# A change to a kernel

A Trainium2 kernel in raw Bass. Each change is traced through the code before it is run; then its result is given, and at the end why.

## The inputs

From the reference program:

~~~python
D_MODEL = 1024
BATCH = 1
SEQ = 512
DEPTH = 2
HEAD_DIM = 64
NSA_HEADS = 8
NSA_KV_GROUPS = 2
NSA_HPG = NSA_HEADS // NSA_KV_GROUPS
CMP_LEN = 32
CMP_STRIDE = 16
CMP_HIDDEN = 256
SEL_BLOCK = 64
SEL_TOPK = 16
WINDOW = 512
NSA_QBLOCK = 64
FORCE_BONUS = 1e4
GLA_HEADS = 4
GLA_DK = 32
GLA_DV = 64
GLA_RANK = 16
GLA_TAU = 16.0
GLA_CHUNK = 64
SG_GROUPS = 4
SG_CH = 64
SG_CHUNK = 128
NSA_W = NSA_HEADS * HEAD_DIM
GLA_W = GLA_HEADS * GLA_DV
SG_W = SG_GROUPS * SG_CH
D_MIX = NSA_W + GLA_W + SG_W
KV_W = NSA_KV_GROUPS * HEAD_DIM
IN_SIZES = (NSA_W, KV_W, KV_W, KV_W, KV_W, KV_W, KV_W, NSA_HEADS * 3,
            GLA_HEADS * GLA_DK, GLA_HEADS * GLA_DK, GLA_W, GLA_RANK, GLA_W, 2 * SG_W)
D_IN = sum(IN_SIZES)
D_FF = -(-8 * D_MODEL // (3 * 256)) * 256
ROPE_THETA = 10000.0
NORM_EPS = 1e-6
DEPTH_2 = 1
GRID_W = 64
CTX_LEN = 256
Q_BLOCK = 128
DIFF_HEADS = 4
DIFF_V_DIM = 2 * HEAD_DIM
DIFF_WIDTH = DIFF_HEADS * DIFF_V_DIM
GQA_Q_HEADS = 8
GQA_KV_HEADS = 2
def setup_inputs(seed=0):
    out = dict(first_inputs(seed))
    for name, value in second_inputs(seed + 1).items():
        if name != "x":
            out[name + "_2"] = value
    return out
def setup_inputs(seed=0):
    import zlib
    import numpy as np
    out = dict(_drawn_inputs(seed))
    spreads = {}
    factors = {'attn_norm': 4.719,
     'cmp_pos_k': 8.0,
     'cmp_pos_v': 3.573,
     'gla_b_up': 5.949,
     'gla_norm': 8.0,
     'sg_ln_g': 8.0,
     'sg_ln_b': 8.0,
     'ffn_norm': 4.953,
     'final_norm': 2.759,
     'b_mod_2': 6.382,
     'norm1_g_2': 8.0,
     'norm2_g_2': 8.0,
     'diff_lq1_2': 8.0,
     'diff_lk1_2': 8.0,
     'diff_lq2_2': 5.757,
     'diff_lk2_2': 3.771,
     'diff_subln_g_2': 8.0,
     'gqa_q_norm_g_2': 8.0,
     'gqa_k_norm_g_2': 8.0,
     'peer_wq_2': 3.835,
     'peer_subkeys_2': 3.808,
     'peer_u_2': 4.279,
     'peer_v_2': 3.805,
     'final_norm_g_2': 2.838}
    for name, (base, spread) in spreads.items():
        noise = np.random.default_rng([zlib.crc32(name.encode()), seed]).standard_normal(out[name].shape)
        drawn = base * np.exp(spread * noise) if base else spread * noise
        out[name] = __import__('jax').numpy.asarray(drawn.astype(out[name].dtype))
    for name, factor in factors.items():
        out[name] = (out[name] * factor).astype(out[name].dtype)
    return out
~~~

## The kernel

This version passes the check below. Parts that the changes do not touch are left out, as marked.

~~~python
import itertools
from contextlib import ExitStack
import numpy as np
import concourse.bass as bass
from concourse import mybir
F32 = mybir.dt.float32
F32R = mybir.dt.float32r
BF16 = mybir.dt.bfloat16
U32 = mybir.dt.uint32
ALU = mybir.AluOpType
ACT = mybir.ActivationFunctionType
AX_X = mybir.AxisListType.X
# ... lines 13 to 15 left out
S = 512
# ... lines 17 to 22 left out
NC_BLK = (S - 32) // 16 + 1
# ... lines 24 to 44 left out
class Sems:
    def __init__(self, nc, ctx):
        self.nc, self.ctx = nc, ctx
# ... lines 48 to 89 left out
def rmsnorm(nc, C, src, gain, dst, n=S, shift=None, kt=KT, store=None):
    with ExitStack() as ctx:
# ... lines 92 to 113 left out
        def _(dve):
# ... lines 115 to 117 left out
            for k in range(kt):
# ... lines 119 to 121 left out
                if shift is not None:
# ... lines 123 to 126 left out
        def _(sp):
            if store is not None:
                for k in range(kt):
                    sp.wait_ge(done if shift is not None else scaled, k + 1)
# ... lines 131 to 198 left out
def project_tokens(nc, C, weight, width, tiles, x_high, x_low, dst):
    with ExitStack() as ctx:
# ... lines 201 to 209 left out
        half = width // 2
# ... lines 211 to 219 left out
        def _(pe):
            for t in range(tiles):
                for c in range(2):
# ... lines 223 to 225 left out
                    cols = slice(c * half, (c + 1) * half)
                    for k in range(KT):
                        if at == 0:
                            pe.wait_ge(low_done, k + 1)
                        nc.tensor.matmul(acc[:, at % 4, 0:half], x_high(k, t), w_high[:, k, cols], start=(k == 0), stop=False)
                        nc.tensor.matmul(acc[:, at % 4, 0:half], x_high(k, t), w_low[:, k, cols], start=False, stop=False)
                        mm = nc.tensor.matmul(acc[:, at % 4, 0:half], x_low(k, t), w_high[:, k, cols], start=False,
# ... lines 233 to 235 left out
        def _(act):
# ... lines 237 to 239 left out
            for t in range(tiles):
                for c in range(2):
                    act.wait_ge(mm_done, 2 * t + c + 1)
                    nc.scalar.activation(out[:, t, c * half:(c + 1) * half], acc[:, (2 * t + c) % 4, 0:half],
# ... lines 244 to 250 left out
def project_add_split(nc, C, weight, kt, x_high, x_low, x, gate=None):
    with ExitStack() as ctx:
# ... lines 253 to 257 left out
        mm_done, added = sem.two("mm_done", 1), sem.two("added", 1)
# ... lines 259 to 266 left out
        def _(pe):
            def body(p, s):
                pe.wait_ge(added[s], p + 1)
# ... lines 270 to 282 left out
        def _(dve):
# ... lines 284 to 287 left out
            def add(p, s):
                dve.wait_ge(mm_done[s], p + 2)
                xt = x[:, 2 * p + s, :]
                g = 1.0 if gate is None else gate[:, bass.ds(2 * p + s, 1)]
                nc.vector.scalar_tensor_tensor(xt, acc[:, s, :], g, xt, ALU.mult, ALU.add).then_inc(added[s], 1)
# ... lines 293 to 373 left out
def rope(nc, C, src, dst, n, cos, sin, rot, cols=S, col0=0, head_gain=None):
    with ExitStack() as ctx:
# ... lines 376 to 384 left out
        x = zn if head_gain is not None else z
        ready, unit, first = (normed, 1, 2) if head_gain is not None else (landed, 16, 16)
        last = summed2 if cos is not None else normed
        fin = out if cos is not None else zn
# ... lines 389 to 395 left out
        def _(pe):
            def body(p, s):
                if head_gain is not None:
# ... lines 399 to 402 left out
                if cos is not None:
                    pe.wait_ge(sin_done[s], p + 1)
                    pe.wait_ge(ready[s], unit * p + first)
                    nc.tensor.matmul(turned[:, s, :cols], rot[:, :], x[:, s, :],
                                     start=True, stop=True).then_inc(turn_done[s], 1)
            paired(pe, n, body)
        @block.scalar
        def _(act):
            def body(p, s):
                if head_gain is not None:
                    act.wait_ge(landed[s], 16 * (p + 1))
                    nc.scalar.activation(sq[:, s, :], z[:, s, :], ACT.Square).then_inc(squared[s], 1)
                    act.wait_ge(summed[s], p + 1)
                    nc.scalar.activation(a[:, s, :], total[:, s, :cols], ACT.Sqrt, bias=C.eps[:, 0:1],
                                         scale=1.0 / HD).then_inc(rooted[s], 1)
                act.wait_ge(last[s], p + 2)
                act.dma_start(dst[bass.ds((2 * p + s) * P, P), col0:col0 + cols], fin[:, s, :]).then_inc(stored[s], 16)
            paired(act, n, body)
            for s in range(min(2, n)):
                act.wait_ge(stored[s], 16 * ((n + 1 - s) // 2) + 16)
        @block.vector
        def _(dve):
            def body(p, s):
                if head_gain is not None:
                    dve.wait_ge(rooted[s], p + 1)
                    nc.vector.reciprocal(b[:, s, :], a[:, s, :]).then_inc(inverted[s], 1)
                    dve.wait_ge(inverted[s], p + 2)
                    if cos is None:
                        dve.wait_ge(stored[s], 16 * p + 16)
                    nc.vector.scalar_tensor_tensor(zn[:, s, :], z[:, s, :], head_gain, b[:, s, :], ALU.mult,
                                                   ALU.mult).then_inc(normed[s], 1)
                    dve.wait_ge(normed[s], p + 2)
                else:
                    dve.wait_ge(landed[s], 16 * (p + 1))
                if cos is not None:
                    nc.vector.tensor_tensor(a[:, s, :], x[:, s, :], cos[:, :], ALU.mult).then_inc(cos_done[s], 1)
                    dve.wait_ge(turn_done[s], p + 1)
                    nc.vector.tensor_tensor(b[:, s, :], turned[:, s, :cols], sin[:, :], ALU.mult).then_inc(sin_done[s], 1)
                    dve.wait_ge(cos_done[s], p + 1)
                    dve.wait_ge(sin_done[s], p + 2)
                    dve.wait_ge(stored[s], 16 * p + 16)
# ... lines 444 to 450 stand in the diff
        self.pad = keys + keys % 2
        self.kw = [min(P, keys - j * P) for j in range(self.kt)]
        self.q0 = [j * P if kind == "causal" else 0 for j in range(self.kt)]
        if kind == "small":
            self.pieces = [("small", None)]
        elif kind == "causal":
            self.pieces = [("row", t) for t in range(ST)]
        else:
            self.pieces = [("row", 0), ("row", 1), ("tails", 0), ("row", 2), ("row", 3), ("tails", 2)]
    def blocks(self, t):
        return t + 1 if self.kind == "causal" else self.kt
def running(counts):
    return [0] + list(itertools.accumulate(counts))
def warm_up(nc, C, bank):
    for _ in range(WARM):
        nc.tensor.matmul(bank[:, :], C.ident_r[:, :], C.ident_r[:, :].unsqueeze(1).to_broadcast([P, S // P, P]),
                         start=True, stop=True)
def attention(nc, C, items, q_src, k_src, v_src, n_q, n_k, n_v, keypad, dv, out, gates=None, own_mask=None, lam=None,
              subln=None):
    N = len(items)
    wide = dv == P
    HALVES = 2 if wide else 1
    NT = ST // HALVES
    W = dv + 1
    KTM = max(x.kt for x in items)
    RING, LEAD = 4, 2
    piece0 = running([len(x.pieces) for x in items])
    block0 = running([x.kt for x in items])
# ... lines 479 to 485 stand in the diff
        sb = lambda shape, dt=F32: ctx.enter_context(sbuf(nc, shape, dt))
        q_in, k_in = sb([P, RING, S]), sb([P, RING, keypad])
        q_twice, q_low = sb([P, n_q, S], F32R), sb([HD + 1, n_q, S], F32R)
        k_both, k_one = sb([P, n_k, keypad], F32R), sb([HD + 1, n_k, keypad], F32R)
        v = sb([P, n_v, KTM, W])
        prob = sb([P, 2, KTM, S])
        rowmax, top = sb([P, 4, 2, ST]), sb([P, 4, ST])
        minus = sb([P, 4, ST], F32R)
        floor, rden, factor = sb([P, 2, ST]), sb([P, 2, ST]), sb([P, 2, ST])
        part = sb([P, 2, NT, dv])
        if wide:
            gain, squares = sb([P, P]), sb([P, ST, P])
            ssq, root, rms = sb([P, N // 2, ST]), sb([P, N // 2, ST]), sb([P, N // 2, ST])
        scores = ctx.enter_context(psum(nc, [P, 2, S], F32))
        shifted = ctx.enter_context(psum(nc, [P, 2, S], F32))
        summed = ctx.enter_context(psum(nc, [P, 3, S], F32))
        if not wide:
            sums_sb = sb([W, 2, S])
        row = ctx.enter_context(psum(nc, [P, S], F32))
        q_landed, k_landed = [[sem.one(f"{n}_landed{r}") for r in range(RING)] for n in "qk"]
        v_landed = [sem.one(f"v_landed{r}") for r in range(n_v)]
        (q_high, q_lowered, k_high, k_lowered, scores_made, max_read, minus_made, row_made, row_placed, shifted_made,
         exp_read, pv_done, pv_half, ones_set, floored, inverted, factored, taken, added, top_made, gain_landed,
         squared, rooted, scaled, sums_copied, sums_turned) = [
            sem.one(x) for x in (
                "q_high", "q_lowered", "k_high", "k_lowered", "scores_made", "max_read", "minus_made", "row_made",
                "row_placed", "shifted_made", "exp_read", "pv_done", "pv_half", "ones_set", "floored", "inverted",
                "factored", "taken", "added", "top_made", "gain_landed", "squared", "rooted", "scaled", "sums_copied", "sums_turned")]
        block = ctx.enter_context(nc.Block())
        def result(i, u):
            tiles = slice(u * NT, (u + 1) * NT)
            at = (i // 2 if wide else items[i].q) * dv
            return out[:, tiles, at:at + dv]
        @block.sync
        def _(sp):
            for i in range(N):
                x = items[i]
                if x.first_k:
                    n, r = ks_by[i], ks_by[i] % RING
                    if n >= RING:
                        sp.wait_ge(k_lowered, n - RING + 1)
                    for half in range(2):
                        sp.dma_start(k_in[half * HD:(half + 1) * HD, r, 0:x.pad], k_src(x.k)).then_inc(k_landed[r], 16)
                if x.first_q:
# ... lines 530 to 532 left out
                    for half in range(2):
                        sp.dma_start(q_in[half * HD:(half + 1) * HD, r, :], q_src(x.q)).then_inc(q_landed[r], 16)
                if x.first_v:
                    at = v[0:x.keys, x.v, 0, 0:dv] if x.keys < P else v[:, x.v, 0:x.kt, 0:dv]
                    sp.dma_start(at, v_src(x.v)).then_inc(v_landed[x.v], 16)
                if i == 0 and wide:
                    sp.dma_start(gain[:, :], subln.to_broadcast([P, P])).then_inc(gain_landed, 16)
        @block.tensor
        def _(pe):
            def raw(i, n):
                x = items[i]
                kind, t = x.pieces[n]
                at = piece0[i] + n
                bank = at % 2
                if n == 0:
                    pe.wait_ge(q_high, qs_by[i] + x.first_q)
                    pe.wait_ge(k_high, ks_by[i] + x.first_k)
# ... lines 550 to 552 left out
                if kind == "small":
                    for t in range(ST):
                        nc.tensor.matmul(scores[:, bank, t * 32:t * 32 + x.pad], qt(t), k_one[0:HD, x.k, 0:x.pad],
                                         start=True, stop=True)
                        mm = nc.tensor.matmul(scores[:, bank, t * 32:t * 32 + x.keys], C.ident_b[:, :],
                                              own_mask[0][:, t, 0:x.keys], start=False, stop=True, skip_group_check=True)
                elif kind == "row":
                    n = (t + 1) * P if x.kind == "causal" else min(S, x.keys)
                    mm = nc.tensor.matmul(scores[:, bank, 0:n], qt(t), k_one[0:HD, x.k, 0:n], start=True, stop=True)
                    if x.kind == "causal":
                        mm = nc.tensor.matmul(scores[:, bank, n - P:n], C.ident_b[:, :], C.mask_q[:, :],
                                              start=False, stop=True, skip_group_check=True)
                else:
                    for u in range(2):
                        w = x.keys - S
                        mm = nc.tensor.matmul(scores[:, bank, u * w:(u + 1) * w], qt(t + u), k_one[0:HD, x.k, S:x.keys],
# ... lines 569 to 578 left out
            def shift(i, j):
                x = items[i]
                at = block0[i] + j
                if j == 0:
                    pe.wait_ge(row_placed, i + 1)
                    pe.wait_ge(q_lowered, qs_by[i] + x.first_q)
                    pe.wait_ge(k_lowered, ks_by[i] + x.first_k)
# ... lines 586 to 591 left out
                if x.kind == "causal":
                    mm = nc.tensor.matmul(shifted[:, at % 2, x.q0[j]:x.q0[j] + P], C.ident_b[:, :], C.mask_k[:, :],
                                          start=False, stop=True, skip_group_check=True)
                if x.kind == "small":
                    mm = nc.tensor.matmul(to, C.ident_b[0:x.keys, 0:x.keys], own_mask[1][0:x.keys, :],
                                          start=False, stop=True, skip_group_check=True)
                mm.then_inc(shifted_made, 1)
            def values(i, t):
                x = items[i]
                u, tt = t // NT, t % NT
                half = HALVES * i + u
                if t == 0 and x.first_v:
                    pe.wait_ge(v_landed[x.v], 16)
                if tt == 0 and half >= 3:
                    pe.wait_ge(taken, half - 2)
                pe.wait_ge(exp_read, block0[i] + x.blocks(t))
                for j in range(x.blocks(t)):
                    mm = nc.tensor.matmul(summed[:, half % 3, tt * W:(tt + 1) * W], prob[0:x.kw[j], i % 2, j, t * P:(t + 1) * P],
# ... lines 610 to 615 left out
            def sums(i, j):
                x = items[i]
                if j == 0:
                    if x.first_v:
# ... lines 620 to 636 left out
            for i in range(LEAD):
                for n in range(len(items[i].pieces)):
# ... lines 639 to 641 left out
            for i in range(N):
                x = items[i]
                ahead = [] if i + LEAD >= N else list(range(len(items[i + LEAD].pieces)))
                late = [] if i == 0 else list(range(ST if wide else items[i - 1].kt))
                for j in range(x.kt):
# ... lines 647 to 653 left out
                    for t in late[:-(-len(late) // left)]:
                        if wide:
# ... lines 656 to 659 left out
                if not wide and i >= 2:
                    turn_sums(i - 2)
            for t in range(ST if wide else items[-1].kt):
                if wide:
# ... lines 664 to 666 left out
            if not wide:
# ... lines 668 to 670 left out
        def _(dve):
# ... lines 672 to 675 left out
            def maxima(i):
                x = items[i]
                if i >= 4:
                    dve.wait_ge(minus_made, i - 3)
                for n, (kind, t) in enumerate(x.pieces):
                    at = piece0[i] + n
                    bank = at % 2
                    dve.wait_ge(scores_made, at + 1)
                    if kind == "small":
                        op = nc.vector.tensor_reduce(rowmax[:, i % 4, 0, :],
                                                     scores[:, bank, 0:ST * 32].rearrange("p (t n) -> p t n", n=32)
                                                     [:, :, 0:x.keys], AX_X, ALU.max)
                    elif kind == "row":
                        n = (t + 1) * P if x.kind == "causal" else min(S, x.keys)
                        op = nc.vector.tensor_reduce(rowmax[:, i % 4, 0, t:t + 1], scores[:, bank, 0:n], AX_X, ALU.max)
                    else:
                        op = nc.vector.tensor_reduce(rowmax[:, i % 4, 1, t:t + 2],
                                                     scores[:, bank, :].rearrange("p (u n) -> p u n", u=2), AX_X, ALU.max)
                    op.then_inc(max_read, 1)
                dve.wait_ge(max_read, piece0[i + 1])
                if i >= 4:
                    dve.wait_ge(row_made, i - 3)
                if x.kind == "full":
                    nc.vector.tensor_tensor(top[:, i % 4, :], rowmax[:, i % 4, 0, :], rowmax[:, i % 4, 1, :],
                                            ALU.max).then_inc(top_made, 1)
                    dve.wait_ge(top_made, i + 1)
                    most = top[:, i % 4, :]
                else:
                    most = rowmax[:, i % 4, 0, :]
                nc.vector.tensor_scalar(minus[:, i % 4, :], most, MAX_FLOOR, -1.0, ALU.max,
                                        ALU.mult).then_inc(minus_made, 1)
            def finish(i, u):
                x = items[i]
                half = HALVES * i + u
                w = half % 2
                if not wide:
                    dve.wait_ge(sums_turned, i + 1)
                elif u == HALVES - 1:
                    dve.wait_ge(pv_done, i + 1)
                else:
                    dve.wait_ge(pv_half, i + 1)
                got = summed[:, half % 3 if wide else 2, 0:NT * W].rearrange("p (t d) -> p t d", d=W)
                if half >= 2:
                    dve.wait_ge(taken, half - 1)
# ... lines 720 to 732 stand in the diff
                elif wide and i % 2:
                    nc.vector.tensor_scalar(factor[:, w, 0:NT], rden[:, w, 0:NT], lam[:, 0:1], None,
                                            ALU.mult).then_inc(factored, 1)
                    dve.wait_ge(factored, HALVES * (i // 2) + u + 1)
                    by = factor
                to = result(i, u)
                if adds_to(i):
                    n = adds_by[i] + u
                    if n >= 2:
                        dve.wait_ge(added, n - 1)
                    to = part[:, n % 2, :, :]
                nc.vector.tensor_tensor(to, got[:, :, 0:dv], by[:, w, 0:NT].unsqueeze(2).to_broadcast([P, NT, dv]),
                                        ALU.mult).then_inc(taken, 1)
            def square(h):
                d = out[:, :, h * P:(h + 1) * P]
                dve.wait_ge(added, 2 * h + 2)
                nc.vector.tensor_tensor(squares[:, :, :], d, d, ALU.mult).then_inc(squared, 1)
                dve.wait_ge(squared, 2 * h + 1)
                nc.vector.tensor_reduce(ssq[:, h, :], squares[:, :, :], AX_X, ALU.add).then_inc(squared, 1)
            for i in range(LEAD):
                maxima(i)
            for i in range(N):
                if i + LEAD < N:
                    maxima(i + LEAD)
                if wide and i:
                    for u in range(HALVES):
                        finish(i - 1, u)
                if not wide and i >= 2:
                    finish(i - 2, 0)
                if wide and i >= 3 and i % 2:
                    square((i - 3) // 2)
            if not wide:
                finish(N - 2, 0)
            for u in range(HALVES):
                finish(N - 1, u)
            if wide:
                square(N // 2 - 1)
                dve.wait_ge(rooted, 1)
                nc.vector.reciprocal(rms[:, :, :], root[:, :, :]).then_inc(scaled, 1)
                dve.wait_ge(scaled, 1)
# ... lines 773 to 783 left out
        def _(act):
            def heighten(i):
                x = items[i]
                if x.first_k:
# ... lines 788 to 791 left out
                if x.first_q:
# ... lines 793 to 795 left out
            def placed(i):
                act.wait_ge(row_made, i + 1)
                nc.scalar.activation(q_low[HD:HD + 1, items[i].q, :], row[0:1, :], ACT.Copy).then_inc(row_placed, 1)
# ... lines 799 to 802 left out
                nc.scalar.activation(sums_sb[:, i % 2, :], summed[0:W, i % 2, :], ACT.Copy).then_inc(sums_copied, 1)
            for i in range(min(LEAD + 1, N)):
                heighten(i)
            placed(0)
            for i in range(N):
                x = items[i]
                for j in range(x.kt):
                    if j == 0 and i >= 2:
                        act.wait_ge(pv_done, i - 1)
                    act.wait_ge(shifted_made, block0[i] + j + 1)
                    nc.scalar.activation(prob[0:x.kw[j], i % 2, j, x.q0[j]:S],
                                         shifted[0:x.kw[j], (block0[i] + j) % 2, x.q0[j]:S],
                                         ACT.Exp, scale=HD ** -0.5).then_inc(exp_read, 1)
                    if j == 0:
                        if i + 1 < N:
                            placed(i + 1)
                        if not wide and i >= 2:
                            copy_sums(i - 2)
                        if i + LEAD + 1 < N:
                            heighten(i + LEAD + 1)
            if not wide:
                copy_sums(N - 2)
                copy_sums(N - 1)
            if wide:
                act.wait_ge(squared, N)
                nc.scalar.activation(root[:, :, :], ssq[:, :, :], ACT.Sqrt, bias=C.eps[:, 0:1],
                                     scale=1 / P).then_inc(rooted, 1)
        @block.gpsimd
        def _(pool):
            def lower(i):
                x = items[i]
                if x.first_k:
                    n, r = ks_by[i], ks_by[i] % RING
                    pool.wait_ge(k_high, n + 1)
                    nc.gpsimd.tensor_tensor(k_both[0:HD, x.k, 0:x.pad], k_in[0:HD, r, 0:x.pad],
                                            k_one[0:HD, x.k, 0:x.pad].bitcast(F32), ALU.subtract).then_inc(k_lowered, 1)
                if x.first_q:
                    n, r = qs_by[i], qs_by[i] % RING
                    pool.wait_ge(q_high, n + 1)
                    nc.gpsimd.tensor_tensor(q_low[0:HD, x.q, :], q_in[0:HD, r, :], q_twice[0:HD, x.q, :].bitcast(F32),
                                            ALU.subtract).then_inc(q_lowered, 1)
# ... lines 844 to 851 stand in the diff
                lower(i)
            for i in range(N):
                if i + LEAD + 1 < N:
                    lower(i + LEAD + 1)
                if adds_to(i):
                    for u in range(HALVES):
                        add(i, u)
def turn_back(nc, C, src, count, dst):
    with ExitStack() as ctx:
        sem = Sems(nc, ctx)
        ps = ctx.enter_context(psum(nc, [P, 4, S], F32))
        turned, taken = sem.one("turned"), sem.one("taken")
        block = ctx.enter_context(nc.Block())
        @block.tensor
        def _(pe):
            for c in range(count):
                if c >= 4:
                    pe.wait_ge(taken, c - 3)
                for t in range(ST):
                    mm = nc.tensor.transpose(ps[:, c % 4, t * P:(t + 1) * P], src[:, t, c * P:(c + 1) * P], C.ident[:, :])
                mm.then_inc(turned, 1)
        @block.scalar
        def _(act):
            for c in range(count):
                act.wait_ge(turned, c + 1)
                nc.scalar.activation(dst[:, c, :], ps[:, c % 4, :], ACT.Copy).then_inc(taken, 1)
def cast_masks(nc, src_q, src_k, cmp_q, cmp_k):
    with ExitStack() as ctx:
        sem = Sems(nc, ctx)
        q, k = ctx.enter_context(sbuf(nc, [P, ST, 32], F32)), ctx.enter_context(sbuf(nc, [32, S], F32))
        landed, cast = sem.one("landed"), sem.one("cast")
        block = ctx.enter_context(nc.Block())
        @block.sync
        def _(sp):
            sp.dma_start(q[:, :, :], src_q).then_inc(landed, 16)
            sp.dma_start(k[:, :], src_k).then_inc(landed, 16)
        @block.vector
        def _(dve):
            dve.wait_ge(landed, 32)
            nc.vector.tensor_copy(cmp_q[:, :, :], q[:, :, :]).then_inc(cast, 1)
            nc.vector.tensor_copy(cmp_k[:, :], k[:, :]).then_inc(cast, 1)
def gates_and_rank(nc, C, weight, h, gates, rank_d):
    with ExitStack() as ctx:
# ... lines 895 to 919 left out
        def _(act):
# ... lines 921 to 924 left out
            nc.scalar.activation(gates[:, :, :], turned[:, :, :], ACT.Copy)
def compress(nc, C, zT, w1s, w1_landed, w2, pos, kc_d, vc_d):
    nb = NC_BLK
# ... lines 928 to 1016 left out
def spatial_gate(nc, C, zT, ztok, w_d, b_d, lng_d, lnb_d, mix):
    G = 4
    with ExitStack() as ctx:
# ... lines 1020 to 1051 left out
        def _(dve):
# ... lines 1053 to 1068 left out
            nc.vector.tensor_tensor(wm[:, :, :], w[:, :, :], C.causal[:, :].unsqueeze(1).to_broadcast([P, G, P]),
# ... lines 1070 to 1082 left out
def gla(nc, C, zT, ztok, rank_d, wup_d, bup_d, norm_d, mix):
    H, DK = 4, 32
    with ExitStack() as ctx:
# ... lines 1086 to 1114 left out
        def _(pe):
            pe.wait_ge(landed, 128)
            nc.tensor.matmul(acc[:, 0, :], wup[:, :], rank[:, :], start=True, stop=True).then_inc(z_mm, 1)
            for n, s in enumerate(levels):
# ... lines 1119 to 1168 left out
        def _(dve):
# ... lines 1170 to 1184 left out
            def make_factors(n, s):
# ... lines 1186 to 1193 left out
                half = s // 2
                bv = b[:, :].rearrange("p (n s) -> p n s", s=s)
                dv = diff[:, :].rearrange("p (n s) -> p n s", s=s)
                ref = bv[:, :, half - 1:half].to_broadcast([P, S // s, half])
                nc.vector.tensor_tensor(dv[:, :, half:s], bv[:, :, half:s], ref, ALU.subtract).then_inc(diffed, 1)
                nc.vector.tensor_tensor(dv[:, :, 0:half], ref, bv[:, :, 0:half], ALU.subtract).then_inc(diffed, 1)
# ... lines 1200 to 1336 left out
def peer_pick(nc, C, qT, keys, stream, ids, weights):
    T = TOPK
    with ExitStack() as ctx:
# ... lines 1340 to 1345 left out
        best, pos, half, halff = sb([P, ST, T]), sb([P, ST, T], U32), sb([P, 2, ST, T], U32), sb([P, 2, ST, T])
# ... lines 1347 to 1356 left out
        def _(sp):
            with sp.Fori(0, PH) as h:
                sp.wait_ge(mm_done, h + 1)
                for p in range(2):
                    sp.dma_start(q[:, p, :], qT[bass.ds((2 * h + p) * P, P), :]).then_inc(landed, 16)
                    sp.dma_start(kk[:, p, :], keys[2 * h + p]).then_inc(landed, 16)
# ... lines 1363 to 1383 left out
        def _(dve):
            with dve.Fori(0, PH) as h:
# ... lines 1386 to 1418 left out
                                            ALU.subtract))
                did(nc.vector.tensor_scalar(half[:, 0, :, :], pos[:, :, :], 4, None, ALU.logical_shift_right))
                did(nc.vector.tensor_scalar(half[:, 1, :, :], pos[:, :, :], T - 1, None, ALU.bitwise_and))
                after()
                did(nc.vector.tensor_copy(halff[:, :, :, :], half[:, :, :, :]))
                for p in range(2):
                    after()
                    did(nc.vector.tensor_tensor(hot[:, :, :],
                                                halff[:, p, :, :].rearrange("p t k -> p (t k)").unsqueeze(2)
                                                .to_broadcast([P, ST * T, T]),
                                                C.iota[:, 0:T].unsqueeze(1).to_broadcast([P, ST * T, T]), ALU.is_equal))
                    after()
                    did(nc.vector.tensor_tensor(hot2[:, :, :].rearrange("p (t k) a -> p t k a", t=ST),
                                                hot[:, :, :].rearrange("p (t k) a -> p t k a", t=ST),
                                                idf[:, p, :, :].unsqueeze(2).to_broadcast([P, ST, T, T]), ALU.mult))
                    after()
                    did(nc.vector.tensor_reduce(found[:, p, :], hot2[:, :, :], AX_X, ALU.add))
                after()
                cols = bass.ds(h * T, T)
                first, rest = slice(0, GT * T), slice(GT * T, ST * T)
                tiled = lambda x: x.rearrange("p (t k) -> p t k", k=T)
                did(nc.vector.scalar_tensor_tensor(stream[:, :, cols], tiled(found[:, 0, first]), float(NKEY),
                                                   tiled(found[:, 1, first]), ALU.mult, ALU.add))
                for p in range(2):
                    did(nc.vector.tensor_copy(ids[:, p, :, cols], tiled(found[:, p, rest])))
                dve.wait_ge(exp_done, h + 1)
                did(nc.vector.tensor_reduce(tot[:, :], exps[:, :, :], AX_X, ALU.add))
                after()
                did(nc.vector.reciprocal(inv[:, :], tot[:, :]))
                after()
                did(nc.vector.tensor_tensor(weights[:, :, cols], exps[:, :, :],
                                            inv[:, :].unsqueeze(2).to_broadcast([P, ST, T]), ALU.mult))
                after()
                assert step[0] == STEPS, (step[0], STEPS)
RING = 8
HELD = 3
QUARTER = 32
GROUP = 8
def peer_experts(nc, C, hT, h_tok, stream, ids, weights, ut, u, v, u_in, y):
    DENSE = (ST - GT) * P
    GROUPS = DENSE // GROUP
# ... lines 1460 to 1466 stand in the diff
            return max(0, EARLY * (step + GROUPS + 1) // GROUPS)
        return EARLY + (ROWS - EARLY) * (step + 1) // NKEY
    def row(n):
        return n // (2 * PICKS), n // PICKS % 2, n % PICKS
    with ExitStack() as ctx:
        sem = Sems(nc, ctx)
        sb = lambda shape, dt=F32: ctx.enter_context(sbuf(nc, shape, dt))
        rows, odd = sb([P, RING, D]), sb([P, D])
        v_in = sb([P, HELD, D])
        gate = sb([P, 2, QUARTER, DENSE])
        hot, part = sb([P, 2, GROUP, NKEY]), sb([P, 2, GROUP, QUARTER])
        picked = sb([P, 3, DENSE])
        act_out, w = sb([P, 2, DENSE]), sb([P, 3, DENSE])
        dots, dots_g, dots_w = sb([P, GT, PICKS]), sb([P, GT, PICKS]), sb([P, GT, PICKS])
        a_ps = ctx.enter_context(psum(nc, [P, 2, S], F32))
        g_ps = ctx.enter_context(psum(nc, [P, 2, S], F32))
        y_ps = ctx.enter_context(psum(nc, [P, 4, S], F32))
        gathered = [sem.one(f"gathered{r}") for r in range(RING)]
        used = [sem.one(f"used{r}") for r in range(RING)]
        u_landed = [sem.one(f"u_landed{r}") for r in range(HELD)]
        v_landed = [sem.one(f"v_landed{r}") for r in range(HELD)]
        turned, copied, hot_made, gates_made, gates_taken, a_made, gelu_done, w_made, y_made = [sem.one(x) for x in (
            "picks_turned", "picks_copied", "hot_made", "gates_made", "gates_taken", "a_made", "gelu_done", "w_made", "y_made")]
        dots_gelu, dots_weighed, summed, y_taken = [sem.one(x) for x in ("dots_gelu", "dots_weighed", "summed", "y_taken")]
        block = ctx.enter_context(nc.Block())
        def wait_row(eng, n):
            eng.wait_ge(used[n % RING], n // RING + 1)
        @block.sync
        def _(sp):
            for s in range(NKEY):
                if s >= HELD:
                    sp.wait_ge(a_made, s - HELD + 1)
                sp.dma_start(u_in[:, s % HELD, :], ut[s]).then_inc(u_landed[s % HELD], 16)
                if s >= HELD:
                    sp.wait_ge(y_made, s - HELD + 1)
                sp.dma_start(v_in[:, s % HELD, :], v[s * P:(s + 1) * P, :]).then_inc(v_landed[s % HELD], 16)
        @block.gpsimd
        def _(pool):
            for n in range(ROWS):
                t, f, j = row(n)
                if n >= RING:
# ... lines 1508 to 1512 left out
        def _(pe):
            for d in range(ST - GT):
                for x, src in enumerate((ids[:, 0, d, :], ids[:, 1, d, :], weights[:, GT + d, :])):
                    mm = nc.tensor.transpose(a_ps[:, d, x * P:(x + 1) * P], src, C.ident[:, :])
                mm.then_inc(turned, 1)
            def gates(n):
# ... lines 1519 to 1535 left out
            def down(s):
                pe.wait_ge(w_made, s + 1)
                pe.wait_ge(v_landed[s % HELD], 16 * (s // HELD + 1))
                for t in range(ST - GT):
                    for half in range(2):
                        mm = nc.tensor.matmul(y_ps[:, 2 * t + half, :], w[:, s % 3, t * P:(t + 1) * P],
                                              v_in[:, s % HELD, half * S:(half + 1) * S], start=(s == 0), stop=(s == NKEY - 1))
                mm.then_inc(y_made, 1)
            for n in range(GROUPS):
                gates(n)
            for s in range(NKEY):
                up(s)
                if s + GROUPS < QUARTERS * GROUPS:
                    gates(s + GROUPS)
# ... lines 1550 to 1553 left out
        def _(act):
# ... lines 1555 to 1558 left out
            def take(n):
                q, g = n // GROUPS, n % GROUPS
# ... lines 1561 to 1573 left out
            for n in range(GROUPS):
                take(n)
                gelu_dots(n - GROUPS)
            for s in range(NKEY):
# ... lines 1578 to 1581 left out
                if s + GROUPS < QUARTERS * GROUPS:
                    take(s + GROUPS)
# ... lines 1584 to 1588 left out
        def _(dve):
            def one_hot(n):
                q, g = n // GROUPS, n % GROUPS
# ... lines 1592 to 1632 left out
            for n in range(GROUPS):
                one_hot(n)
                use_rows(n - GROUPS)
            for s in range(NKEY):
                if s + GROUPS < QUARTERS * GROUPS:
                    one_hot(s + GROUPS)
                q = s // QUARTER
                dve.wait_ge(gelu_done, s + 1)
                if s % QUARTER == 0:
                    dve.wait_ge(gates_taken, GROUPS * (q + 1))
# ... lines 1643 to 1647 left out
INPUTS = dict(
# ... lines 1649 to 1656 left out
    gq_g=(P, 1), gk_g=(P, 1), wq=(2 * PH, P, D), keys=(2 * PH, P, NKEY),
    peer_ut=(NKEY, P, D), peer_u=(NKEY * NKEY, D), peer_v=(NKEY * NKEY, D),
    c_ident=(P, P), c_ones64=(P, P), c_rot=(P, P), c_rot2=(P, P), c_cos=(P, S), c_sin=(P, S), c_cos2=(P, S),
    c_sin2=(P, S), c_kcos=(HD, 2 * NC_BLK), c_ksin=(HD, 2 * NC_BLK), c_causal=(P, P), c_levels=(P, 8, P),
# ... lines 1661 to 1692 left out
        xT, hT = sb([P, KT, S]), sb([P, KT, S])
        with ExitStack() as keep:
            block1(nc, A, C, xT, hT, keep)
        if stop in (None, "b2"):
            block2(nc, A, C, xT, hT)
        store_x(nc, xT, hT, out, stop)
def store_x(nc, xT, hT, out, stop):
    moves = [(out[k * P:(k + 1) * P, :], (xT if stop == "b1" else hT)[:, k, :]) for k in range(KT)]
    load_all(nc, moves)
def block1(nc, A, C, xT, hT, keep):
    dram = lambda name, shape: nc.dram_tensor(name, shape, F32).ap()
    zT, ztok, mix = dram("zT", (Z_ROWS, S)), dram("ztok", (S, T_COLS)), dram("mix", (D, S))
    roped = dram("roped", (768, S))
    rank_d = dram("rank", (16, S))
    kc_d, vc_d = dram("kc", (2, HD, NC_BLK + 1)), dram("vc", (2, NC_BLK, HD))
    load_all(nc, [(xT[:, k, :], A["xT"][k * P:(k + 1) * P, :]) for k in range(KT)])
    gates = keep.enter_context(sbuf(nc, [P, ST, 24], F32))
    with nc.Fori(0, DEPTH) as l:
        with ExitStack() as ctx:
            gain = ctx.enter_context(sbuf(nc, [P, KT], F32))
            load_all(nc, [(gain[:, :], A["gains1"][l])])
            rmsnorm(nc, C, xT, gain, hT)
        with ExitStack() as ctx:
            h_high, h_low = [ctx.enter_context(sbuf(nc, [P, KT, S], F32R)) for _ in range(2)]
            halve(nc, hT, h_high, h_low)
            project(nc, C, A["w_fm"][l], Z_ROWS // P, lambda k: h_high[:, k, :], lambda k: h_low[:, k, :], S, zT)
            project_tokens(nc, C, A["w_tm"][l], T_COLS, ST, lambda k, t: h_high[:, k, t * P:(t + 1) * P],
                           lambda k, t: h_low[:, k, t * P:(t + 1) * P], ztok)
        gates_and_rank(nc, C, A["w_small"][l], hT, gates, rank_d)
        with ExitStack() as ctx:
            sb = lambda shape, dt=F32: ctx.enter_context(sbuf(nc, shape, dt))
            w1s, w1_landed = sb([P, 2, 16, 256]), Sems(nc, ctx).one("w1_landed")
            for j in range(2):
                nc.sync.dma_start(w1s[:, j, :, :], A["cw1"][l, j]).then_inc(w1_landed, 16)
            cos, sin, C.rot, C.kc_cos, C.kc_sin = sb([P, S]), sb([P, S]), sb([P, P]), sb([HD, 2 * NC_BLK]), sb([HD, 2 * NC_BLK])
            load_all(nc, [(cos[:, :], A["c_cos"]), (sin[:, :], A["c_sin"]), (C.rot[:, :], A["c_rot"]),
                          (C.kc_cos[:, :], A["c_kcos"]), (C.kc_sin[:, :], A["c_ksin"])])
            rope(nc, C, zT[Z_Q:Z_Q + 512, :], roped[0:512, :], 4, cos, sin, C.rot)
            rope(nc, C, zT[Z_KS:Z_KW + P, :], roped[512:768, :], 2, cos, sin, C.rot)
            compress(nc, C, zT, w1s, w1_landed, A["cw2"][l], A["cpos"][l], kc_d, vc_d)
        with ExitStack() as ctx:
# ... lines 1734 to 1741 stand in the diff
                return roped[krow[b] + g * HD:krow[b] + (g + 1) * HD, :] if b else kc_d[g]
            def v_src(v):
                b, g = v // 2, v % 2
                cols = slice(vcol[b] + g * HD, vcol[b] + (g + 1) * HD) if b else None
                return ztok[:, cols].rearrange("(t p) d -> p t d", p=P) if b else vc_d[g]
            attention(nc, C, items, lambda h: roped[h * HD:(h + 1) * HD, :], k_src, v_src, 8, 6, 6, S, HD, heads,
                      gates=gates, own_mask=(cmp_q, cmp_k))
            turn_back(nc, C, heads, 4, hT)
        with ExitStack() as ctx:
            C.level_mask = ctx.enter_context(sbuf(nc, [P, 8, P], F32))
            load_all(nc, [(C.level_mask[:, :, :], A["c_levels"])])
            gla(nc, C, zT, ztok, rank_d, A["gla_up"][l], A["gla_b"][l], A["gla_g"][l], mix)
        with ExitStack() as ctx:
            C.causal = ctx.enter_context(sbuf(nc, [P, P], F32))
            load_all(nc, [(C.causal[:, :], A["c_causal"])])
            spatial_gate(nc, C, zT, ztok, A["sg_w"][l], A["sg_b"][l], A["sg_lng"][l], A["sg_lnb"][l], mix)
        load_all(nc, [(hT[:, k, :], mix[k * P:(k + 1) * P, :]) for k in range(4, KT)])
        with ExitStack() as ctx:
            h_high, h_low = [ctx.enter_context(sbuf(nc, [P, KT, S], F32R)) for _ in range(2)]
            halve(nc, hT, h_high, h_low)
            project_add_split(nc, C, A["w_out"][l], KT, lambda k: h_high[:, k, :], lambda k: h_low[:, k, :], xT)
        with ExitStack() as ctx:
            gain = ctx.enter_context(sbuf(nc, [P, KT], F32))
            load_all(nc, [(gain[:, :], A["gains2"][l])])
            rmsnorm(nc, C, xT, gain, hT)
        with ExitStack() as ctx:
            a_high, a_low = [ctx.enter_context(sbuf(nc, [P, FT, S], F32R)) for _ in range(2)]
            ffn_up(nc, C, A["w_ffn"][l], hT, a_high, a_low)
            project_add_split(nc, C, A["w_down"][l], FT, lambda k: a_high[:, k, :], lambda k: a_low[:, k, :], xT)
    with ExitStack() as ctx:
        gain = ctx.enter_context(sbuf(nc, [P, KT], F32))
        load_all(nc, [(gain[:, :], A["gain_end"])])
        rmsnorm(nc, C, xT, gain, hT)
    load_all(nc, [(xT[:, :, :], hT[:, :, :])])
def block2(nc, A, C, xT, hT):
    dram = lambda name, shape: nc.dram_tensor(name, shape, F32).ap()
    N2 = CTX + S
    y, yc = dram("y", (Y_ROWS, S)), dram("yc", (YC_ROWS, CTX))
    ytok = dram("ytok", (N2, Y2_COLS))
    qr, kr = dram("qr", (1024, S)), dram("kr", (YC_ROWS, N2))
    qp = dram("qp", (2048, S))
    with ExitStack() as ctx:
# ... lines 1784 to 1817 left out
        with ExitStack() as c2:
            mixed = c2.enter_context(sbuf(nc, [P, ST, D], F32))
            attention(nc, C, [Item(m, m, m // 2, "full", N2, True, True, m % 2 == 0) for m in range(8)],
                      lambda m: qr[m * HD:(m + 1) * HD, :], lambda m: kr[m * HD:(m + 1) * HD, :],
                      lambda v: tokens(v * P, P), 8, 8, 4, N2, P, mixed, lam=lam, subln=A["subln"])
            attention(nc, C, [Item(h, h // 4, h // 4, "full", N2, True, h % 4 == 0, h % 4 == 0) for h in range(8)],
# ... lines 1824 to 1834 left out
        with ExitStack() as c2:
# ... lines 1836 to 1840 left out
            peer_pick(nc, C, qp, A["keys"], stream, ids, weights)
# ... lines 1842 to 1857 left out
def constants():
# ... lines 1859 to 1863 left out
    def turned(half):
        r = np.zeros((P, P), f)
        for m in range(P):
            if m % (2 * half) < half:
                r[m + half, m] = -1
            else:
                r[m - half, m] = 1
        return r
    c["c_rot"], c["c_rot2"] = turned(32), turned(16)
    def table(pos, half):
        inv = (1.0 / (f(10000.0) ** (np.arange(half, dtype=f) / f(half)))).astype(f)
# ... lines 1875 to 1879 left out
    cos, sin = table(np.arange(NC_BLK) * 16 + 31, 32)
# ... lines 1881 to 1887 left out
    for n, s in enumerate(GLA_LEVELS[:7]):
# ... lines 1889 to 1905 left out
def laid_out(I):
# ... lines 1907 to 1917 left out
    small = cat((1280, 24), (1816, 16))
    a["w_small"] = small.reshape(DEPTH, KT, P, 40).transpose(0, 2, 1, 3)
# ... lines 1920 to 1944 left out
    a["keys"] = I["peer_subkeys_2"][0].reshape(2 * PH, NKEY, P).transpose(0, 2, 1)
# ... lines 1946 to 1949 left out
def kernel(**inputs):
# ... lines 1951 to 1953 left out
    arrays = laid_out({n: np.asarray(v) for n, v in inputs.items()})
    args = {}
    for n, shape in INPUTS.items():
        assert arrays[n].shape == tuple(shape), (n, arrays[n].shape, shape)
        args[n] = nc.dram_tensor(n, shape, F32, kind="ExternalInput").ap()
    out = nc.dram_tensor("out_x", (D, S), F32, kind="ExternalOutput").ap()
# ... lines 1960 to 1962 left out
~~~

## The check

Each version is built for the chip and then run in the instruction-level simulator with its race detector on. The run must end, and the outputs must be finite and agree with the reference within bounds. A version can fail by a data race, a semaphore race, a deadlock, NaN or inf, wrong values, a read of memory that it has not written, or a refusal by the build. The simulator fills memory that was never written with NaN and refuses most reads of bytes that still belong to an earlier tile. The race detector takes semaphore waits and drains, with what follows from them, as order. Queue order serves between TensorE's matmuls and transposes, except in the row-tile case below; on another engine it does not order a compute instruction's write after an earlier compute instruction's read, whatever the distance. It also counts as data races, when nothing orders them, two engines on one PSUM bank and 32-partition quadrant, reads included; two matmuls from different row tiles of one tiling mode into one bank and quadrant; and two Pool instructions in which different Q7 cores both read or both write the same 16 partitions, the cores being counted from each operand's start partition. A wait on an engine's compute instruction covers its earlier compute instructions. Most reads of SBUF or PSUM bytes last written under another tensor's name are refused, padding included.

## Change 1, to the kernel above

~~~diff
--- before.py
+++ after.py
@@ -444,7 +444,8 @@
                     nc.vector.tensor_tensor(out[:, s, :], a[:, s, :], b[:, s, :], ALU.add).then_inc(summed2[s], 1)
             paired(dve, n, body)
 class Item:
-    def __init__(self, q, k, v, kind, keys, first_q=False, first_k=False, first_v=False):
+    def __init__(self, q, k, v, kind, keys, first_q=False, first_k=False, first_v=False, branch=0):
+        self.branch = branch
         self.q, self.k, self.v, self.kind, self.keys = q, k, v, kind, keys
         self.first_q, self.first_k, self.first_v = first_q, first_k, first_v
         self.kt = (keys + P - 1) // P
@@ -479,7 +480,7 @@
     qs_by = running([x.first_q for x in items])
     ks_by = running([x.first_k for x in items])
     def adds_to(i):
-        return (gates is not None and i >= n_q) or (wide and i % 2 == 1)
+        return (gates is not None and not items[i].first_q) or (wide and i % 2 == 1)
     adds_by = running([HALVES * adds_to(i) for i in range(N)])
     with ExitStack() as ctx:
         sem = Sems(nc, ctx)
@@ -720,13 +721,13 @@
                 sums = got[:, :, dv]
                 if x.kind == "small":
                     nc.vector.tensor_scalar(floor[:, w, 0:NT], sums, 1e-30, None, ALU.max).then_inc(floored, 1)
-                    dve.wait_ge(floored, half + 1)
+                    dve.wait_ge(floored, sum(y.kind == "small" for y in items[:i + 1]))
                     sums = floor[:, w, 0:NT]
                 nc.vector.reciprocal(rden[:, w, 0:NT], sums).then_inc(inverted, 1)
                 dve.wait_ge(inverted, half + 1)
                 by = rden
                 if gates is not None:
-                    nc.vector.tensor_tensor(factor[:, w, :], rden[:, w, :], gates[:, :, 3 * x.q + i // n_q],
+                    nc.vector.tensor_tensor(factor[:, w, :], rden[:, w, :], gates[:, :, 3 * x.q + x.branch],
                                             ALU.mult).then_inc(factored, 1)
                     dve.wait_ge(factored, i + 1)
                     by = factor
@@ -844,8 +845,8 @@
             def add(i, u):
                 n = adds_by[i] + u
                 pool.wait_ge(taken, HALVES * i + u + 1)
-                if n >= n_q:
-                    pool.wait_ge(added, n - n_q + 1)
+                if gates is not None and n % 2:
+                    pool.wait_ge(added, n)
                 place = result(i, u)
                 nc.gpsimd.tensor_tensor(place, part[:, n % 2, :, :], place, ALU.add).then_inc(added, 1)
             for i in range(min(LEAD + 1, N)):
@@ -1460,7 +1461,7 @@
     assert GROUPS == QUARTER
     QUARTERS = NKEY // QUARTER
     ROWS = 2 * GT * PICKS
-    EARLY = 3 * GROUPS
+    EARLY = GROUPS
     tok0 = GT * P
     def dealt(step):
         if step < 0:
@@ -1734,8 +1735,8 @@
             sb = lambda shape, dt=F32: ctx.enter_context(sbuf(nc, shape, dt))
             heads, cmp_q, cmp_k = sb([P, ST, 8 * HD]), sb([P, ST, 32], BF16), sb([32, S], BF16)
             cast_masks(nc, A["c_cmp_q"], A["c_cmp_k"], cmp_q, cmp_k)
-            items = [Item(h, 2 * b + h // 4, 2 * b + h // 4, kind, keys, b == 0, h % 4 == 0, h % 4 == 0)
-                     for b, kind, keys in ((0, "small", NC_BLK), (1, "causal", S), (2, "causal", S)) for h in range(8)]
+            items = [Item(h, 2 * b + h // 4, 2 * b + h // 4, kind, keys, b == 1, h % 4 == 0, h % 4 == 0, b)
+                     for h in range(8) for b, kind, keys in ((1, "causal", S), (2, "causal", S), (0, "small", NC_BLK))]
             krow, vcol = (None, 512, 640), (None, T_VS, T_VW)
             def k_src(k):
                 b, g = k // 2, k % 2
~~~

### Trace

1. The diff, hunk by hunk.
 - `Item` gains a `branch` field.
 - `adds_to(i)` tests `not items[i].first_q` in place of `i >= n_q`. It feeds `adds_by`, `part` slots and the `added` semaphore.
 - `finish`: the `floored` wait becomes a count of small items, and the gate column becomes `3 * x.q + x.branch`.
 - `add`: the Pool wait on `added` is made for odd `n` with gates only.
 - `peer_experts`: `EARLY` falls from 3·GROUPS to GROUPS.
 - `items`: 24 items become head-major, with branches 1, 2, 0 per head. So i = 3h is causal (first_q), 3h+1 causal, 3h+2 small.

2. Gate index and `floored`. The old order had `i // n_q` equal to the branch; the new field carries the same number, so column 3q+b is unchanged. Small items are i = 2, 5, …, 23. At i = 2 the sum is 1, at i = 11 it is 4, and at i = 23 it is 8. Each small finish increments `floored` once, so each wait is met exactly by its own increment. `factored` rises on every item, so `i + 1` is right. `inverted` uses `half + 1` = i+1, also right.

3. `adds_to` and the Pool adds. `result` depends only on `x.q`, so the three items of head h share one slice of `heads`. Item 3h writes it directly (first_q is true). Items 3h+1 and 3h+2 take n = 2h and 2h+1 into `part` slots 0 and 1.
 - n = 0 (item 1): Pool waits `taken >= 2`, which covers DVE's writes for items 0 and 1.
 - n = 1 (item 2): Pool waits `taken >= 3` and `added >= 1`, so the read-modify-write of the slice follows add 0.
 - n = 15 (item 23): `taken >= 24` and `added >= 15`.
 DVE reuses `part` behind `added >= n - 1`; for n = 2 that is 1, which frees slot 0. For the wide call gates is None; each odd item's two halves have their own slice, touched by one add each, so no add there needs another.

4. Key, query and value rings. First_k items are 0, 1, 2, 12, 13, 14, with loads n = 0..5. Item 13 has n = 4 and waits `k_lowered >= 1`, which lower(0) supplies long before. Query loads are at i = 3h; their reuse lines are left out. The running counts `ks_by` and `qs_by` are prefix sums over the new order, so `ks_by[i] + x.first_k` still covers the key of item i: at i = 3 it is 3, and k = 2 was loaded first. `v_landed[x.v]` is waited at the first item that loads it.

5. Score and `prob` buffers. `piece0` and `block0` are sums over the new list. Item 0 has pieces 0–3, item 1 has 4–7, item 2 has 8, item 3 has 9–12, with banks `at % 2`. `prob` slot i % 2 waits `pv_done >= i - 1`. A small item writes and reads only partitions 0:31 of block 0, so the differing kinds do not expose unwritten bytes.

6. Buffers indexed by head and not by item. `q_low` is `[HD + 1, n_q, S]`. Its row HD is written per item: `nc.scalar.activation(q_low[HD:HD + 1, items[i].q, :], row[0:1, :], ACT.Copy).then_inc(row_placed, 1)`. That row is the item's negated maximum, made from `minus[:, i % 4, :]`. `shift(i, 0)` waits `row_placed >= i + 1`. The matmul lines that read it are left out, but this wait and the HD+1 height of `q_low` and `k_one` show that `shift` uses it for its scores.
 In the old order the next item with the same q stood eight items later. In the new one items 0, 1 and 2 all have q = 0. Does anything keep `placed(1)` from overwriting the row that item 0 still uses?

7. ACT for i = 0. It waits `shifted_made >= 1`, does exp(0,0), then at j == 0 calls `placed(1)`, before exp(0,1), exp(0,2) and exp(0,3). `placed(1)` waits only `row_made >= 2`. That is a signal about `row`, not about item 0's remaining shifts. Item 0 is causal with kt = 4, so shift(0,1), shift(0,2) and shift(0,3) each read row HD of `q_low[:, 0, :]` on columns 128:512, 256:512 and 384:512. All these ranges lie inside the 512 columns that `placed(1)` writes.

8. Order on the PE side. `shifted` has two banks, so shift(0,2) needs the bank of exp(0,0), and shift(0,3) the bank of exp(0,1). ACT issues exp(0,1) after `placed(1)`. The PE must therefore issue the row matmul of item 1 before shift(0,3), or the two engines would stop. The exact place is in the omitted lines 647 to 653. One-block items of the passing kernel need that row made in their only trip, which fits a place at j == 0.
 If it is issued there, `row_made` can order only shift(0,0) before the ACT write. shift(0,1) and shift(0,2) have no wait on `row_placed >= 2`, and ACT has no wait on their completion before writing. A PE read and an ACT write of the same SBUF bytes are then unordered.

9. The value consequence. shift(0,3), after exp(0,1), sees item 1's maximum in place of item 0's, while block 0 used item 0's. Blocks of one softmax would be scaled by different factors. The same holds for i = 1, where `placed(2)` follows exp(1,0), and for every head. A small item has one shift, already waited on, and the next item has another head. So two items in three are affected. The finding stands for any schedule of ACT.

10. Does a wait elsewhere close it? `pv_done` and `exp_read` are met by other buffers. `row_placed`, waited at j == 0, guards only the read after the write, for this and the item's later shifts. None guards the overwrite. In the cross-attention calls q equals the item number, so they stay clean.

11. `EARLY`. `assert GROUPS == QUARTER` fixes GROUPS at 32, so `EARLY` is 32. dealt(-1) = 32·32//32 = 32, and the printed return at step NKEY−1 = 127 gives ROWS, so all rows are still dealt. Fewer are dealt before the loop and more in it. Consumers of `dealt` are largely left out; the printed lines show no fault here.

12. Weighing. The overwrite of `q_low` row HD while shifts of the same head remain is met in the first attention call, in item 0. With the row made at j == 0 the detector would report unordered PE reads and the ACT write, ahead of any output comparison. Wrong values would also follow at the end, and would be the first failure only if the hidden issue place ordered every pair. The forecast is a data race on `q_low`.

Verdict before the run: it fails with a data race (chance of passing: 4 in 100).

### Result

The version failed with a data race.

~~~text
RaceCondition: Single-core race (core 0)
WRITE(sbuf180) without proper synchronization with prior op READ(sbuf180) which is PE instruction #652, but this WRITE is only synchronized with PE instructions through #642.
Prior Instruction I-1895 :  PE Matmult out=[dt.float32@psum193_set+640:[[1024, 128], [1, 384]]] in=[dt.float32r@sbuf180_set+128:[[4096, 65], [1, 384]], dt.float32r@sbuf182_set+1152:[[3072, 65], [1, 128]]] start_tensor_calc=False stop_tensor_calc=True tile_size=(128, 128) tile_position=(0, 0) 
Current Instruction I-3416 : ACT Activation wait:S[row_made_218]>=2 out=[dt.float32r@sbuf180_set+262144:[[4096, 1], [1, 512]]] in=[dt.float32@psum196_set:[[512, 1], [1, 512]], 0, 1, 0] func=ActivationFunctionType.Copy  update:S[row_placed_219]++1
~~~

## Trying a fix

Steps 6 to 8 of the trace found this fault. Matmult I-1895, output columns 128:512, is `shift(0, 1)` reading 65 rows of `q_low`; the Activation waiting `row_made_218` >= 2 is `placed(1)`, writing row `HD`. Its PE order ends at #642, before read #652.

~~~diff
--- before.py
+++ after.py
@@ -815,7 +815,7 @@
                                          shifted[0:x.kw[j], (block0[i] + j) % 2, x.q0[j]:S],
                                          ACT.Exp, scale=HD ** -0.5).then_inc(exp_read, 1)
+                    if j == x.kt - 1 and i + 1 < N:
+                        placed(i + 1)
                     if j == 0:
-                        if i + 1 < N:
-                            placed(i + 1)
                         if not wide and i >= 2:
                             copy_sums(i - 2)
~~~

Before `placed(i + 1)` ACT has now waited for the item's last `shifted_made`, which covers every shift of item i, so the overwrite is ordered. One-block items keep their order. The new risk is a deadlock if PE needs the next row placed before finishing the current shifts; `shift(i + 1, 0)` likely stands after them. `copy_sums` and `heighten` stay at j == 0 and likely need no later row. A second fault in hidden lines or under `EARLY` remains possible. Chance of passing: 83 in 100.

The patched version passed the check.

The run confirms that the moved call orders the overwrite after the current item's last shift, with no deadlock in the simulator; the patched version was not run on a chip. The patch cures the fault and keeps the whole change. It gives up placing the next row beside the item's later shifts, also in block 2's attention calls, where neighbours differ in q. Indexing the row by item parity was not tried; the matmul in the message reads its 65 rows from one head's slot, so such a row would need a change to the matmuls as well.

## Why change 1 failed

A row addressed by head may be overwritten only after the last read by the earlier item of that head. Before the change, items of one head stood eight apart, so ACT had waited for all the earlier item's shifts, at its own exponentials, long before it placed the next row of that head.

A chip would be harmed: engines are ordered only by semaphores, and the Trainium skill's architecture page calls unsynchronised access a real hazard. A late shift can mix two items' maxima in one softmax.

The trace in hindsight. The forecast of a data race on `q_low` was right. Steps 6, 7 and 8 decided it, and they hold.

Step 8 placed item 1's row matmul by inference from left-out lines. The run fits that place: the wait on `row_made` gave ACT an order over PE instructions that stopped short of the read. Step 9's wrong values were not seen, since the detector stopped the run first.

The patched version keeps `EARLY = GROUPS` and the adds of the change, so both pass under the check.

To carry over. When a change reorders work items, list each buffer indexed by something other than the item number, and check that the overwrite by the next item with the same index is ordered after the last read of the earlier one. A wait on the producer of the new value covers those reads only where they are themselves ordered before it, as earlier compute instructions of the same engine are when the producer is a compute instruction; here later shifts stood after the producer.
